# A change to a kernel

A Trainium2 kernel in raw Bass. Each change is traced through the code before it is run; then its result is given, and at the end why.

## The inputs

From the reference program:

~~~python
D_MODEL = 1024
BATCH = 1
SEQ = 256
DEPTH = 2
DEC_BATCH = 8
DEC_SEQ = 8
PAST_LEN = 2048
PAGE_SIZE = 128
N_MIXERS = 2
N_LAYERS_A = (DEPTH + 1) // 2
N_LAYERS_B = DEPTH // 2
A_HEADS = 8
A_KEY = 128
A_VAL = D_MODEL // A_HEADS
B_HEADS = 4
B_KEY = D_MODEL // 2 // B_HEADS
B_VAL = D_MODEL // B_HEADS
B_GATE_RANK = 16
B_GATE_NORMALIZER = 16.0
CHUNK = 16
MEM_LEN = 256
X_HEADS = 4
X_HEAD_DIM = D_MODEL // X_HEADS
N_EXPERTS = 16
N_GROUPS = 4
EXPERTS_PER_GROUP = N_EXPERTS // N_GROUPS
TOP_K = 2
D_EXPERT = 512
DN_ALPHA = (2 * DEPTH) ** 0.25
DN_BETA = (8 * DEPTH) ** -0.25
LN_EPS = 1e-5
RMS_EPS = 1e-6
A_IN = 2 * A_HEADS * A_KEY + A_HEADS * A_VAL + D_MODEL
B_IN = 2 * B_HEADS * B_KEY + B_HEADS * B_VAL + D_MODEL + B_GATE_RANK
kernel_name = "hgrn2_gla_memxattn_grouped_moe_step"
F32 = jnp.float32
_drawn_inputs = setup_inputs
def setup_inputs(seed: int = 0) -> dict:
    key = jax.random.key(seed)
    ks = iter(jax.random.split(key, 32))
    def nrm(shape, scale):
        return jax.random.normal(next(ks), shape, F32) * scale
    D = D_MODEL
    return {
        "x_prompt": nrm((BATCH, SEQ, D), 1.0),
        "x_sample": nrm((DEC_BATCH, DEC_SEQ, D), 1.0),
        "state_hgrn": nrm((N_LAYERS_A, DEC_BATCH, A_HEADS, A_KEY, A_VAL), 0.5),
        "state_gla": nrm((N_LAYERS_B, DEC_BATCH, B_HEADS, B_KEY, B_VAL), 1.0),
        "cache_mem_k": nrm((DEPTH, DEC_BATCH, MEM_LEN, X_HEADS, X_HEAD_DIM), 1.0),
        "cache_mem_v": nrm((DEPTH, DEC_BATCH, MEM_LEN, X_HEADS, X_HEAD_DIM), 1.0),
        "mem_prompt": nrm((BATCH, MEM_LEN, D), 1.0),
        "hgrn_w_in": nrm((N_LAYERS_A, D, A_IN), D ** -0.5),
        "hgrn_lb_logits": nrm((DEPTH + 1, A_HEADS * A_KEY), 0.1),
        "hgrn_norm_g": 1.0 + nrm((N_LAYERS_A, A_VAL), 0.02),
        "hgrn_w_out": nrm((N_LAYERS_A, A_HEADS * A_VAL, D), DN_BETA * (A_HEADS * A_VAL) ** -0.5),
        "gla_w_in": nrm((N_LAYERS_B, D, B_IN), D ** -0.5),
        "gla_w_gk2": nrm((N_LAYERS_B, B_GATE_RANK, B_HEADS * B_KEY), B_GATE_RANK ** -0.5),
        "gla_b_gk2": nrm((N_LAYERS_B, B_HEADS * B_KEY), 0.02),
        "gla_norm_g": 1.0 + nrm((N_LAYERS_B, B_VAL), 0.02),
        "gla_w_out": nrm((N_LAYERS_B, B_HEADS * B_VAL, D), DN_BETA * (B_HEADS * B_VAL) ** -0.5),
        "xattn_w_q": nrm((DEPTH, D, D), D ** -0.5),
        "xattn_w_kv": nrm((DEPTH, D, 2 * D), D ** -0.5),
        "xattn_w_o": nrm((DEPTH, D, D), DN_BETA * D ** -0.5),
        "router_w": nrm((D, N_EXPERTS), D ** -0.5),
        "router_bias": nrm((N_EXPERTS,), 0.01),
        "moe_w_gate": nrm((DEPTH, N_EXPERTS, D, D_EXPERT), D ** -0.5),
        "moe_w_up": nrm((DEPTH, N_EXPERTS, D, D_EXPERT), D ** -0.5),
        "moe_w_down": nrm((DEPTH, N_EXPERTS, D_EXPERT, D), DN_BETA * D_EXPERT ** -0.5),
        "ln_g": 1.0 + nrm((DEPTH, 3, D), 0.02),
        "ln_b": nrm((DEPTH, 3, D), 0.02),
    }
def setup_inputs(seed=0):
    import zlib
    import numpy as np
    out = dict(_drawn_inputs(seed))
    spreads = {}
    factors = {'hgrn_norm_g': 3.232, 'gla_b_gk2': 6.455, 'gla_norm_g': 8.0}
    for name, (base, spread) in spreads.items():
        noise = np.random.default_rng([zlib.crc32(name.encode()), seed]).standard_normal(out[name].shape)
        drawn = base * np.exp(spread * noise) if base else spread * noise
        out[name] = __import__('jax').numpy.asarray(drawn.astype(out[name].dtype))
    for name, factor in factors.items():
        out[name] = (out[name] * factor).astype(out[name].dtype)
    return out
~~~

## The kernel

This version passes the check below. Parts that the changes do not touch are left out, as marked.

~~~python
from contextlib import ExitStack
import concourse.bass as bass
from concourse import mybir
F32 = mybir.dt.float32
F32R = mybir.dt.float32r
I32 = mybir.dt.int32
U32 = mybir.dt.uint32
ACT = mybir.ActivationFunctionType
ALU = mybir.AluOpType
AX_X = mybir.AxisListType.X
P = 128
D = 1024
KT = D // P
LAYERS = 2
# ... lines 15 to 17 left out
TILES = 3
# ... lines 19 to 21 left out
XH = 4
EXPERTS, GROUPS, EPG = 16, 4, 4
F = 512
ALPHA = (2 * LAYERS) ** 0.25
LN_EPS, RMS_EPS = 1e-5, 1e-6
# ... lines 27 to 60 left out
def chunk_no(db):
    k = 2 * db
    for l in range(LAYERS):
# ... lines 64 to 108 left out
def live(t):
    return P if t < 2 else NT - 2 * P
# ... lines 111 to 114 left out
def decoder_step(nc, a):
    with ExitStack() as ctx:
        def sb(name, shape, dt=F32):
            return ctx.enter_context(nc.sbuf_tensor(name, shape, dt))
        def sem(name):
            return ctx.enter_context(nc.semaphore(name))
        with nc.sbuf_tensor("raw", [P, NR, 4, NB], F32) as raw:
            pass
        w_lo = sb("w_lo", [P, NR, 4, NB], F32R)
        with nc.sbuf_tensor("hi_raw", [P, NH, 4, NB], F32) as hi_raw:
            pass
        w_hi = sb("w_hi", [P, NH, 4, NB], F32R)
        x = sb("x", [P, TILES, D])
        xt_hi = sb("xt_hi", [P, KT, TILES * P], F32R)
        xt_lo = sb("xt_lo", [P, KT, TILES * P], F32R)
        ln_gb = sb("ln_gb", [P, 2, D])
# ... lines 131 to 136 stand in the diff
        mask_far = sb("mask_far", [P, P], U32)
        mask4 = sb("mask4", [P, 4])
        own_rows = sb("own_rows", [P, 32])
        mask8 = sb("mask8", [P, 64], U32)
        carry = sb("carry", [P, NT])
        lb_rows = sb("lb_rows", [P, 3, 8])
        lb = sb("lb", [P, 8])
        one_m_lb = sb("one_m_lb", [P, 8])
        lb_tmp = sb("lb_tmp", [P, 8])
        gain_a = sb("gain_a", [P, 1])
        gain_b = sb("gain_b", [P, 2])
        b_gk = sb("b_gk", [P, 4])
        w_gk = sb("w_gk", [16, 512])
        lr_hi = sb("lr_hi", [P, KT, 16], F32R)
        lr_lo = sb("lr_lo", [P, KT, 16], F32R)
        r_hi = sb("r_hi", [P, KT, EXPERTS], F32R)
        r_lo = sb("r_lo", [P, KT, EXPERTS], F32R)
        r_bias = sb("r_bias", [P, EXPERTS])
        g_base = sb("g_base", [P, GROUPS])
        e_rank = sb("e_rank", [P, EXPERTS])
        stats = sb("stats", [P, TILES, 12])
        mean_var = sb("mean_var", [P, TILES, 2])
        rstd = sb("rstd", [P, TILES])
        u_slot = sb("u_slot", [P, TILES])
        comb4 = sb("comb4", [P, TILES, EPG])
        n_last = sb("n_last", [1, 1], I32)
# ... lines 163 to 166 left out
        st_kv = stage("kv", {"mem": ([P, 2, D], F32), "out": ([P, 2, 2, NB], F32),
# ... lines 168 to 170 left out
        for l in range(LAYERS):
            H, V, VB, _ = mixer_shape(l)
            own = {"q": ([P, H, NT], F32), "k": ([P, H, NT], F32), "b": ([P, H, NT], F32), "e": ([P, 4, H, NT], F32),
                   "v": ([P, TILES, D], F32), "s0": ([P, 2 + l, SAMPLES, V], F32), "sq": ([P, VB, NT], F32), "y": ([P, VB, NT], F32),
# ... lines 175 to 197 left out
        st_att = stage("att", {
            "q": ([P, 8, PROMPT], F32), "qs": ([P, 8, SAMPLES, 32], F32), "kt": ([P, KT_SLOTS, 8, MEM], F32),
            "p": ([P, 4, XH, MEM], F32), "pt": ([P, 2, XH, PROMPT], F32), "pts": ([P, 2, 2, XH, P], F32), "rows": ([P, 2, D], F32),
            "mx": ([P, 4, XH], F32), "sum": ([P, 4, XH], F32), "rs": ([P, 4, XH], F32)})
        st_raw = stage("moe_in", {"raw": ([P, MR - NR, 4, NB], F32)})
        st_moe = stage("moe", {
            "lo": ([P, MR - NR, 4, NB], F32R), "hi": ([P, MH - NH, 4, NB], F32R),
            "xn_hi": ([P, TILES, D], F32R), "xn_lo": ([P, TILES, D], F32R), "xg": ([P, D], F32),
            "rt": ([EXPERTS, TILES * P], F32),
            "y_hi": ([P, D], F32R), "y_lo": ([P, D], F32R),
# ... lines 208 to 216 left out
        loaded = [sem(f"w_loaded{i}") for i in range(MR)]
        w_high = sem("w_high")
        w_low = sem("w_low")
        w_used = sem("w_used")
        evac = [sem("evac0"), sem("evac1")]
        xt_ps, xt_h, xt_l, xt_pad = sem("xt_ps"), sem("xt_h"), sem("xt_l"), sem("xt_pad")
        v_high = sem("v_high")
        consts_in, consts = sem("consts_in"), sem("consts")
        ident_made = sem("ident_made")
# ... lines 226 to 231 stand in the diff
        mx_sig, mx_fg, mx_ln, mx_scan = sem("mx_sig"), sem("mx_fg"), sem("mx_ln"), sem("mx_scan")
        mx_lr, mx_lrc, mx_z, mx_min = sem("mx_lr"), sem("mx_lrc"), sem("mx_z"), sem("mx_min")
        hd_t, hd_e, hd_tab, hd_kp, hd_qp = sem("hd_t"), sem("hd_e"), sem("hd_tab"), sem("hd_kp"), sem("hd_qp")
        hd_lev, hd_carry, hd_sc, hd_tr = sem("hd_lev"), sem("hd_carry"), sem("hd_sc"), sem("hd_tr")
        hd_sel, hd_kt, hd_u, hd_mid, hd_end = sem("hd_sel"), sem("hd_kt"), sem("hd_u"), sem("hd_mid"), sem("hd_end")
        hd_kh, hd_kl, hd_km, hd_vh, hd_vl = sem("hd_kh"), sem("hd_kl"), sem("hd_km"), sem("hd_vh"), sem("hd_vl")
        hd_in, hd_os, hd_sa = sem("hd_in"), sem("hd_os"), sem("hd_sa")
        hd_o, hd_us, hd_ss = sem("hd_o"), sem("hd_us"), sem("hd_ss")
        hd_sq, hd_og, hd_ms, hd_ln, hd_r = sem("hd_sq"), sem("hd_og"), sem("hd_ms"), sem("hd_ln"), sem("hd_r")
        hd_y, hd_hi, hd_fin = sem("hd_y"), sem("hd_hi"), sem("hd_fin")
        s0_in = [sem("s0_in0"), sem("s0_in1"), sem("s0_in2")]
        s0_out = [sem("s0_out0"), sem("s0_out1"), sem("s0_out2")]
        s_out = [sem("s_out0"), sem("s_out1")]
        at_z = sem("at_z")
        at_v = [sem(f"at_v{i}") for i in range(7)]
        at_tr, at_ka, at_kv = sem("at_tr"), sem("at_ka"), sem("at_kv")
        at_sc, at_max, at_exp, at_p = sem("at_sc"), sem("at_max"), sem("at_exp"), sem("at_p")
        at_vs, at_pt, at_pta, at_ptv, at_pv = sem("at_vs"), sem("at_pt"), sem("at_pta"), sem("at_ptv"), sem("at_pv")
        at_ona, at_onv, at_ot, at_oh, at_ol = sem("at_ona"), sem("at_onv"), sem("at_ot"), sem("at_oh"), sem("at_ol")
        rt_w, rt_c, rt_ps, rt_e, rt_g, rt_pos, rt_n, rt_comb = sem("rt_w"), sem("rt_c"), sem("rt_ps"), sem("rt_e"), sem("rt_g"), sem("rt_pos"), sem("rt_n"), sem("rt_comb")
        mo = [{k: sem(f"mo{l}_{k}") for k in (
            "xh", "xl", "side", "read", "p", "step", "xgh", "sil", "h", "t", "hth", "htl", "yh", "yl", "scaled")}
            for l in range(LAYERS)]
# ... lines 255 to 257 left out
        def lo_at(r):
            return w_lo[:, r] if r < NR else st_moe["lo"][:, r - NR]
# ... lines 260 to 263 left out
        def hi_at(r):
            return w_hi[:, r] if r < NH else st_moe["hi"][:, r - NH]
# ... lines 266 to 291 left out
        def _(sp):
            def load(k, groups, src, dst=None):
                l = 0 if k < CHUNKS0 else 1
                n = k - NR - keys_no(l)
                if k >= CHUNKS0 and k - CHUNKS0 < NR:
                    sp.wait_ge(w_used, at(CHUNKS0 - 7 + slot_of(k), groups, GCH))
                elif 0 <= n < BATCHES:
                    sp.wait_ge(at_tr, 4 * (BATCHES * l + n + 1))
                elif k >= NR:
                    sp.wait_ge(w_used, at(k - NR + 1, groups, GCH))
                sp.dma_start(raw[:, slot_of(k)] if dst is None else dst, src).then_inc(loaded[slot_of(k)], 16)
            def memory(l, kind, n):
                if n == 0:
                    for par in range(2):
                        sp.wait_ge(kv_out[par], 16 * KV_BLOCKS // 2)
                src = a["mem_k_prompt" if kind == "k" else "mem_v_prompt"][l, 0] if n == 0 else a["cache_mem_" + kind][l, n - 1]
                return src.rearrange("(p t) (u h) d -> p t u (h d)", p=P, u=2)
            def values(l, n):
                sp.dma_start(value_at(n).rearrange("p (t u) c -> p t u c", u=2), memory(l, "v", n)).then_inc(at_v[n if n < NH else n - 2], 16)
            def dense(first, last, groups):
                for k in range(first, last):
                    l = 0 if k < CHUNKS0 else 1
                    n = k - keys_no(l)
                    if 0 <= n < KV_CHUNKS:
# ... lines 316 to 322 left out
                        elif (kind, n) == ("v", 4):
                            sp.wait_ge(at_sc, 3 * l + 2)
                            values(l, 5)
                    else:
# ... lines 327 to 329 left out
                        if n == KV_CHUNKS + 1:
                            sp.wait_ge(at_sc, 3 * l + 3)
                            for n in range(6, BATCHES):
                                values(l, n)
            def group(l, base, groups, g, first):
                order = [4, 5, 6, 7, 0, 1, 2, 3] + list(range(MR, GCH)) if first else range(GCH)
                for j in order:
# ... lines 337 to 344 left out
                    if first and NR <= j < MR:
                        sp.wait_ge(at_ol, 4 * (l + 1))
                    elif first and j < NR:
                        sp.wait_ge(w_used, at(base - NR + j + 1, groups, GCH))
                    else:
                        sp.wait_ge(w_used, at(base + j - MR + 1, groups, GCH))
                    sp.dma_start(raw_at(j % MR), src).then_inc(loaded[j % MR], 16)
            sp.dma_start(st_kv["mem"][:, :, :], a["mem_prompt"][0].rearrange("(t p) c -> p t c", p=P)).then_inc(mem_in, 16)
# ... lines 353 to 355 left out
            sp.dma_start(x[:, 0:2, :], a["x_prompt"][0].rearrange("(t p) c -> p t c", p=P)).then_inc(x_in, 16)
            sp.dma_start(x[0:64, 2, :], a["x_sample"].rearrange("b t c -> (b t) c")).then_inc(x_in, 16)
            groups = None
            done = 3
            for l in range(LAYERS):
                H, V, VB, _ = mixer_shape(l)
# ... lines 362 to 365 left out
                def state_in(h):
                    n = 8 * l + h
                    if h >= 3:
                        sp.wait_ge(s0_out[h % 3], 16 * (states_no(l, h) - 1))
                    elif h == 2 and l == 0:
                        sp.wait_ge(hd_qp, 2)
                    sp.dma_start(m["states"][h % 3], s_in[:, h].rearrange("b k v -> k b v")).then_inc(s0_in[h % 3], 16)
                dense(done, in_end(l), groups)
                sp.wait_ge(mx_scan, 8 * l + H)
# ... lines 375 to 379 left out
                for h in range(H):
                    n = 8 * l + h
                    sp.wait_ge(hd_end, n + 1)
                    sp.dma_start(s_fin[h], m["st"][:, n % 2, V:2 * V]).then_inc(s_out[n % 2], 16)
                    sp.wait_ge(hd_ss, us_done(l, h + 1))
                    sp.dma_start(s_new[:, h].rearrange("b k v -> k b v"), m["states"][h % 3]).then_inc(s0_out[h % 3], 16)
                    if h + 3 < H:
                        state_in(h + 3)
                last = CHUNKS0 if l == 0 else CHUNKS1
                dense(done, last, groups)
                done = last
                group(l, last, 0 if groups is None else groups, 0, True)
                sp.wait_ge(rt_n, l + 1)
                nl = sp.value_load(n_last[0:1, 0:1], min_val=3, max_val=11)
                with sp.Fori(1, nl) as i:
# ... lines 395 to 400 stand in the diff
                sp.wait_ge(s0_out[b], 16 * states_all(1, b))
        @block.gpsimd
        def _(pool):
            steps = [0]
            def link(ins):
                steps[0] += 1
                ins.then_inc(pool_step, 1)
                pool.wait_ge(pool_step, steps[0])
# ... lines 409 to 417 left out
                     (w_gk[:, :], a["gla_w_gk2"][0]),
                     (w_lr[:, :, :], a["gla_w_in"][0][:, 3072:3088].rearrange("(k p) n -> p k n", p=P)),
                     (router[:, :, :], a["router_w"].rearrange("(k p) n -> p k n", p=P)),
                     (r_bias[:, :], a["router_bias"].partition_broadcast(P))]
            small += [(lb_rows[:, r, :], a["hgrn_lb_logits"][r].rearrange("(h p) -> p h", p=P)) for r in range(3)]
            with nc.allow_non_contiguous_dma(reason="a few hundred words, once"):
                for dst, src in small:
# ... lines 425 to 430 stand in the diff
            link(nc.gpsimd.iota(g_base[:], [[P, GROUPS]], base=1, channel_multiplier=0, allow_small_or_imprecise_dtypes=True))
            link(nc.gpsimd.iota(e_rank[:], [[-1, EXPERTS]], base=EXPERTS, channel_multiplier=0, allow_small_or_imprecise_dtypes=True))
            link(nc.gpsimd.memset(mask_f[:], 1.0))
            view = mask_f[:].rearrange("p (c i) -> p c i", i=CH)
            select(view, 0.0, 0, [[CH, P // CH], [1, CH]], -1)
            select(view, 0.0, 0, [[-CH, P // CH], [0, CH]], 1)
            link(nc.gpsimd.tensor_copy(mask_near[:], mask_f[:]))
# ... lines 438 to 452 left out
            for c in range(4):
                rows = slice(32 * c, 32 * c + 32)
                link(nc.gpsimd.tensor_copy(mask4[rows, :], mask_f[rows, 4 * c:4 * c + 4]))
                link(nc.gpsimd.tensor_copy(own_rows[rows, 8 * c:8 * c + 8], ident[rows, 40 * c:40 * c + 8]))
# ... lines 457 to 462 left out
            def load_ln(q):
                if q:
                    pool.wait_ge(ln_done, TILES * q)
                pool.dma_start(ln_gb[:, 0, :], a["ln_g"][q // 3, q % 3].partition_broadcast(P)).then_inc(ln_in, 16)
                pool.dma_start(ln_gb[:, 1, :], a["ln_b"][q // 3, q % 3].partition_broadcast(P)).then_inc(ln_in, 16)
# ... lines 468 to 538 left out
            for l in range(LAYERS):
                H, V, VB, _ = mixer_shape(l)
# ... lines 541 to 556 left out
                    if h + 1 < H:
                        head_mask(l, h + 1)
                pool.wait_ge(hd_fin, l * 8 + H)
                for par in range(2):
                    pool.wait_ge(s_out[par], 16 * (4 * l + H // 2))
                for b in range(3):
                    pool.wait_ge(s0_out[b], 16 * states_all(l, b))
# ... lines 564 to 574 stand in the diff
            def split(k, groups):
                r = slot_of(k)
                act.wait_ge(loaded[r], at(16 * loads_of(k), groups, 16 * GCH // MR))
                for l in range(LAYERS):
                    if k in (in_end(l) + 1, in_end(l) + 2):
                        act.wait_ge(hd_us, us_done(l, mixer_shape(l)[0]))
# ... lines 581 to 586 left out
                nc.scalar.activation(hi_at(hi_slot(k)), raw_at(r), ACT.Copy).then_inc(w_high, 1)
            def split_expert(l, j, g, first):
# ... lines 589 to 591 left out
                nc.scalar.activation(hi_at(j % MH), raw_at(j % MR), ACT.Copy).then_inc(w_high, 1)
# ... lines 593 to 599 left out
                return nc.scalar.activation(out, ins, func, **kw)
            def transposed(u, tiles):
                for kt in range(KT):
                    act.wait_ge(xt_ps, 8 * u + kt + 1)
                    nc.scalar.activation(xt_hi[:, kt, 0:tiles * P], ps[:, kt % 4, 0:tiles * P], ACT.Copy).then_inc(xt_h, 1)
            def tile_rstd(q, t):
# ... lines 606 to 611 stand in the diff
                n = live(t)
                per = NB // n
                for half in range(KT // per):
                    act.wait_ge(xt_ps, turns(u, t) + half + 1)
                    nc.scalar.activation(xt_hi[:, per * half:per * (half + 1), t * P:t * P + n],
                                         ps[:, (0, 2, 7)[t] + half, :].rearrange("p (k s) -> p k s", s=n), ACT.Copy).then_inc(xt_h, 1)
            def layer_norm(q, u, moe=False):
                def rows_hi(t):
                    act.wait_ge(ln_done, TILES * q + t + 1)
                    nc.scalar.activation(st_moe["xn_hi"][:, t, :], x[:, t, :], ACT.Copy).then_inc(mo[q // 3]["xh"], 1)
                tile_rstd(q, 0)
                tile_rstd(q, 1)
                if u:
                    turned(u, 0)
                if moe:
                    rows_hi(0)
                tile_rstd(q, 2)
                if u:
                    turned(u, 1)
                    turned(u, 2)
                if moe:
                    rows_hi(1)
                    rows_hi(2)
            def gate_exps(l, c):
# ... lines 636 to 640 left out
                nc.scalar.activation(e[:, 1, hs, :], e[:, 0, hs, :], ACT.Exp, scale=-gs)
                nc.scalar.activation(e[:, 3, hs, :], e[:, 3, hs, :], ACT.Exp, scale=gs)
                nc.scalar.activation(e[:, 2, hs, :], b, ACT.Exp, scale=gs)
                nc.scalar.activation(e[:, 0, hs, :], e[:, 0, hs, :], ACT.Exp, scale=gs)
                nc.scalar.activation(m["dc"][:, hs, 0:NCH], b[:, :, CH - 1:PROMPT:CH], ACT.Exp, scale=gs)
                nc.scalar.activation(m["dc"][:, hs, NCH:NCH + 8], b[:, :, PROMPT + 7:NT:8], ACT.Exp, scale=gs).then_inc(hd_e, 1)
            def head_keys(l, h):
                m, n = st_mix[l], l * 8 + h
                act.wait_ge(hd_tr, n + 1)
                nc.scalar.activation(m["kt"][:, n % 2], ps[:, 2, 0:PROMPT], ACT.Copy).then_inc(hd_kt, 1)
                if h:
                    act.wait_ge(hd_km, n)
                nc.scalar.activation(high_low_keys(l)[0:96], ps[0:96, 2, PROMPT:2 * PROMPT].rearrange("p (f k) -> p f k", f=2), ACT.Copy).then_inc(hd_kh, 1)
            def head_rows(l, h):
                V, m, n = mixer_shape(l)[1], st_mix[l], l * 8 + h
                act.wait_ge(hd_in, n + 1)
                nc.scalar.activation(m["os"][:, 0], ps[:, 5, 0:2 * V], ACT.Copy).then_inc(hd_os, 1)
            def head_mid(l, h):
# ... lines 659 to 662 left out
                nc.scalar.activation(m["st"][:, n % 2, 0:V], ps[:, 3, 0:V], ACT.Copy).then_inc(hd_mid, 1)
            def head_square(l, h):
# ... lines 665 to 670 left out
                nc.scalar.activation(m["sq"][:], ps[:, b0:b0 + VB, 0:NT], ACT.Square).then_inc(hd_sq, 1)
            def head_norm(l, h):
# ... lines 673 to 677 left out
                nc.scalar.activation(m["rn"][:], ps[:, 4, 0:NT], ACT.Ln, bias=eps[:, 0:1], scale=1.0 / V).then_inc(hd_ln, 1)
                act.wait_ge(hd_ln, n + 1)
                nc.scalar.activation(m["rn"][:], m["rn"][:], ACT.Exp, scale=-0.5).then_inc(hd_r, 1)
                act.wait_ge(hd_y, n + 1)
                nc.scalar.activation(xt_hi[:, h * VB:(h + 1) * VB, 0:NT], m["y"][:], ACT.Copy).then_inc(hd_hi, 1)
# ... lines 683 to 685 left out
            for db in range(KV_BLOCKS):
# ... lines 687 to 689 left out
                block_out(db, None, st_kv["out"][:, par], ps[:, 4 * par:4 * par + 2, :], ACT.Copy).then_inc(evac[par], 1)
            transposed(1, TILES)
            act.wait_ge(consts_in, 160)
            nc.scalar.activation(lr_hi[:], w_lr[:], ACT.Copy)
            nc.scalar.activation(r_hi[:], router[:], ACT.Copy).then_inc(rt_w, 1)
            act.wait_ge(consts, 4)
            nc.scalar.activation(lb_rows[:], lb_rows[:], ACT.Exp).then_inc(consts, 1)
            groups = None
            for l in range(LAYERS):
# ... lines 699 to 703 left out
                if l == 1:
                    act.wait_ge(mx_lr, 1)
                    nc.scalar.activation(m["lr_t"], ps[0:16, 7, 0:NT], ACT.Copy).then_inc(mx_lrc, 1)
                    for hh in range(4):
                        act.wait_ge(mx_z, hh + 1)
                        nc.scalar.activation(m["b"][:, hh, :], ps[:, 4 + hh, 0:NT], ACT.Abs, bias=b_gk[:, hh:hh + 1]).then_inc(mx_lrc, 1)
                    act.wait_ge(mx_lrc, 5)
                    nc.scalar.activation(m["b"][:], m["b"][:], ACT.Exp, scale=-1.0).then_inc(mx_lrc, 1)
                    act.wait_ge(mx_lrc, 6)
                    nc.scalar.activation(m["b"][:], m["b"][:], ACT.Ln, bias=1.0).then_inc(mx_ln, 1)
                for nb in range(IN_BLOCKS[l]):
# ... lines 715 to 724 left out
                    elif kind == "v":
                        if l == 0 and c == 0:
                            for f in range(2):
                                act.wait_ge(mx_fg, f + 1)
                                nc.scalar.activation(m["b"][:, 4 * f:4 * f + 4, :], m["b"][:, 4 * f:4 * f + 4, :], ACT.Ln).then_inc(mx_ln, 1)
                        elif l == 0:
                            gate_exps(0, 0)
                        block_out(db, groups, m["v"][:, 0:2, c * NB:(c + 1) * NB], ps[:, 4 * par:4 * par + 2, :], ACT.Copy)
                        nc.scalar.activation(m["v"][64:P, 2, c * NB:(c + 1) * NB], ps[0:64, 4 * par + 2, :], ACT.Copy).then_inc(v_high, 1)
# ... lines 734 to 739 left out
                    else:
                        if kind == "q":
                            gate_exps(1, 0)
                        block_out(db, groups, m[kind][:], four, ACT.Copy,
                                  scale=float(P) ** -0.5 if kind == "q" else 1.0).then_inc(evac[par], 1)
# ... lines 745 to 762 left out
                for c in range(2):
# ... lines 764 to 766 left out
                    nc.scalar.activation(t_["qs"][:, 4 * c:4 * c + 4, :, 0:8], ps[:, b4:b4 + 4, PROMPT:NT].rearrange("p c (b i) -> p c b i", b=8),
                                         ACT.Copy).then_inc(evac[d2 % 2], 1)
                def keys_out(n):
                    for s in (0, 2):
# ... lines 771 to 773 left out
                        nc.scalar.activation(t_["kt"][:, n % KT_SLOTS, 2 * s:2 * s + 2, :], ps[:, key_bank(n, s), :].rearrange("p (b m) -> p b m", b=2),
                                             ACT.Copy).then_inc(at_ka, 1)
                def exps(t, banks):
                    act.wait_ge(at_max, 4 * l + t + 1)
                    s = ps[:, banks:banks + 2, :].rearrange("p a (b m) -> p (a b) m", b=2)
                    for hh in range(XH):
                        ins = nc.scalar.activation(t_["p"][:, t, hh, :], s[:, hh, :], ACT.Exp,
                                                   bias=t_["mx"][:, t, hh:hh + 1], scale=float(D // XH) ** -0.5,
                                                   accum_out=t_["sum"][:, t, hh:hh + 1])
                    ins.then_inc(at_exp, 1)
                def prompt_pt(r):
                    act.wait_ge(at_pt, 8 * l + r + 1)
                    nc.scalar.activation(t_["pt"][:, r % 2, :, (r // 2) * P:(r // 2 + 1) * P],
                                         ps[:, (0, 1, 6, 7)[r], :].rearrange("p (h q) -> p h q", h=XH), ACT.Copy).then_inc(at_pta, 1)
                def samples_pt(r):
                    act.wait_ge(at_pt, 8 * l + 4 + 2 * r + 1)
                    nc.scalar.activation(t_["pts"][:, r, 0], ps[:, 6 - 2 * r, :].rearrange("p (h s) -> p h s", h=XH), ACT.Copy).then_inc(at_pta, 1)
                def rows_out(r):
# ... lines 792 to 795 left out
                    nc.scalar.activation(t_["rows"][:, r, 0:NB], ps[:, 6 - 2 * r, :], ACT.Copy).then_inc(at_ona, 1)
                def rows_back(r):
                    act.wait_ge(at_ot, 2 * l + r + 1)
                    nc.scalar.activation(xt_hi[:, :, PROMPT + 32 * r:PROMPT + 32 * r + 32].rearrange("p k (b i) -> p k b i", b=4),
                                         ps[:, 2 - 2 * r:4 - 2 * r, :].rearrange("p a (k b i) -> p (a k) b i", k=4, b=4)[:, :, :, 0:8],
                                         ACT.Copy).then_inc(at_oh, 1)
# ... lines 802 to 815 left out
                for c in range(2):
                    act.wait_ge(at_pv, 2 * l + c + 1)
                    nc.scalar.activation(xt_hi[:, 4 * c:4 * c + 4, 0:PROMPT], ps[:, 2 - 2 * c:4 - 2 * c, :].rearrange("p a (b q) -> p (a b) q", b=2),
                                         ACT.Copy).then_inc(at_oh, 1)
# ... lines 820 to 831 left out
                layer_norm(3 * l + 1, 3 + 3 * l, True)
                m, s = st_moe, mo[l]
# ... lines 834 to 837 left out
                nc.scalar.activation(m["rt"][:], ps[0:EXPERTS, 4, 0:TILES * P], ACT.Copy).then_inc(rt_c, 1)
                act.wait_ge(rt_ps, 2 * l + 2)
                nc.scalar.activation(m["sc"][:].rearrange("p t e -> p (t e)"), ps[:, 5, 0:TILES * EXPERTS], ACT.Exp, scale=-1.0).then_inc(rt_e, 1)
                for j in range(2, MH):
                    split_expert(l, j, g0, True)
                def side(i, what, n, k, bank_no=7):
# ... lines 844 to 847 left out
                    if what == "cw":
                        nc.scalar.activation(m["cw"][:], bank[:, 0:EPG], ACT.Copy).then_inc(s["read"], 1)
                    elif what == "pt":
                        nc.scalar.activation(m["pick_t"][:], bank[:, 0:TILES * P], ACT.Copy).then_inc(s["read"], 1)
                    elif what == "g":
                        nc.scalar.activation(m["xg"][:, n * NB:(n + 1) * NB], bank, ACT.Copy).then_inc(s["read"], 1)
                    else:
                        nc.scalar.activation(xt_hi[:, 4 * n:4 * n + 4, 0:P], bank.rearrange("p (k s) -> p k s", k=4), ACT.Copy).then_inc(s["xgh"], 1)
                def sums_out(g):
                    act.wait_ge(w_used, at(base, g, GCH))
                    nc.scalar.activation(m["y_hi"][:].rearrange("p (a c) -> p a c", a=2), ps[:, 4:6, :], ACT.Copy).then_inc(s["yh"], 1)
                def visit(i, first, last_one):
# ... lines 860 to 863 left out
                    for j in range(GCH):
# ... lines 865 to 869 left out
                        if j in T_AFTER:
                            e = T_AFTER[j]
                            act.wait_ge(s["t"], i * EPG + e + 1)
                            nc.scalar.activation(m["ht_hi"][:, e % 2], ps[:, 6, :].rearrange("p (k s) -> p k s", k=4), ACT.Copy).then_inc(s["hth"], 1)
# ... lines 874 to 876 left out
                        if first and 4 <= j < 4 + TILES:
                            act.wait_ge(s["xl"], TILES)
                            nc.scalar.activation(x[:, j - 4, :], x[:, j - 4, :], ACT.Copy, scale=ALPHA).then_inc(s["scaled"], 1)
# ... lines 880 to 886 left out
                nl = act.value_load(n_last[0:1, 0:1], min_val=3, max_val=11)
                with act.Fori(1, nl) as i:
                    visit(i, False, False)
                visit(nl, False, True)
                groups = nl + 1 if groups is None else groups + nl + 1
                sums_out(groups)
                if l == 0:
                    for k in range(NH):
# ... lines 895 to 901 stand in the diff
            def link(ins):
                steps[0] += 1
                ins.then_inc(dve_step, 1)
                dve.wait_ge(dve_step, steps[0])
            def split(k, groups):
                dve.wait_ge(w_high, at(k + 1, groups, GCH))
                nc.vector.tensor_tensor(lo_at(slot_of(k)), raw_at(slot_of(k)), hi_at(hi_slot(k)).bitcast(F32), ALU.subtract).then_inc(w_low, 1)
# ... lines 909 to 923 left out
            def add_tile(db, t, c):
                n = live(t)
                cols = x[0:n, t, c * NB:(c + 1) * NB]
                ins = nc.vector.scalar_tensor_tensor(out=cols, in0=cols, scalar=ALPHA, in1=ps[0:n, 4 * (db % 2) + t, :],
                                                     op0=ALU.mult, op1=ALU.add)
                if t == 2:
                    link(ins)
                    ins = nc.vector.tensor_tensor(cols, cols, ps[64:P, 4 * (db % 2) + t, :], ALU.add)
# ... lines 932 to 934 left out
            def tile_stats(t, c):
                n = live(t)
                return nc.vector.bn_stats(stats[0:n, t, 6 * c:6 * c + 6], x[0:n, t, c * NB:(c + 1) * NB])
            def add_block(db, groups):
# ... lines 939 to 945 left out
                for t in range(TILES):
                    ins = tile_stats(t, 0)
                link(ins)
            def tile_norm(q, t):
                n = live(t)
                link(nc.vector.bn_aggr(mean_var[0:n, t, :], stats[0:n, t, :]))
                nc.vector.tensor_scalar(rstd[0:n, t:t + 1], mean_var[0:n, t, 1:2], LN_EPS, None, ALU.add).then_inc(ln_var, 1)
                dve.wait_ge(ln_in, 32 * (q + 1))
                xt = x[0:n, t, :]
                link(nc.vector.scalar_tensor_tensor(out=xt, in0=xt, scalar=mean_var[0:n, t, 0:1], in1=ln_gb[0:n, 0, :],
# ... lines 956 to 961 stand in the diff
                per = NB // n
                for half in range(KT // per):
                    dve.wait_ge(xt_h, turns(u, t) + half + 1)
                    hi = xt_hi[:, per * half:per * (half + 1), t * P:t * P + n]
                    nc.vector.tensor_tensor(xt_lo[:, per * half:per * (half + 1), t * P:t * P + n],
                                            ps[:, (0, 2, 7)[t] + half, :].rearrange("p (k s) -> p k s", s=n), hi.bitcast(F32), ALU.subtract).then_inc(xt_l, 1)
            def block_norm(db, groups, q, u):
                par = db % 2
                for t in range(TILES):
# ... lines 971 to 980 left out
                    link(tile_stats(t, 1))
                    tile_norm(q, t)
                    if t == 1:
                        turned(u, 0)
                turned(u, 1)
                turned(u, 2)
            def inverse(t):
                link(nc.vector.tensor_scalar(t, t, 1.0, None, ALU.add))
# ... lines 989 to 1006 left out
            link(nc.vector.tensor_tensor(lb_tmp[:], lb_rows[:, 0, :], lb_rows[:, 1, :], ALU.add))
            link(nc.vector.tensor_tensor(lb_tmp[:], lb_tmp[:], lb_rows[:, 2, :], ALU.add))
            link(nc.vector.reciprocal(lb_tmp[:], lb_tmp[:]))
            link(nc.vector.tensor_tensor(lb[:], lb_rows[:, 0, :], lb_tmp[:], ALU.mult))
            link(nc.vector.tensor_scalar(one_m_lb[:], lb[:], -1.0, 1.0, ALU.mult, ALU.add))
# ... lines 1012 to 1015 left out
            for l in range(LAYERS):
# ... lines 1017 to 1021 left out
                def scan(hh):
                    nc.vector.tensor_tensor_scan(m["b"][:, hh, :], carry[:], m["b"][:, hh, :], 0.0, ALU.mult, ALU.add).then_inc(mx_scan, 1)
# ... lines 1024 to 1042 left out
                if l == 1:
                    for hh in range(4):
                        dve.wait_ge(mx_lrc, hh + 2)
                        ins = nc.vector.tensor_scalar(m["e"][:, 1, hh, :], ps[:, 4 + hh, 0:NT], b_gk[:, hh:hh + 1], 0.0, ALU.add, ALU.min)
# ... lines 1047 to 1049 left out
                    link(nc.vector.scalar_tensor_tensor(out=m["b"][:], in0=m["b"][:], scalar=-1.0, in1=m["e"][:, 1], op0=ALU.mult, op1=ALU.add))
# ... lines 1051 to 1053 left out
                for nb in range(IN_BLOCKS[l]):
# ... lines 1055 to 1076 left out
                    if kind == "f":
# ... lines 1078 to 1083 left out
                        nc.vector.tensor_scalar(m["k"][:, hs, :], m["b"][:, hs, :], -1.0, 1.0, ALU.mult, ALU.add).then_inc(mx_fg, 1)
                    if kind == "v":
                        dve.wait_ge(v_high, 2 * l + c + 1)
                        cols = m["v"][64:P, 2, c * NB:(c + 1) * NB]
                        nc.vector.tensor_tensor(cols, cols, ps[64:P, 4 * par + 2, :], ALU.add).then_inc(evac[par], 1)
# ... lines 1089 to 1125 left out
                def head_squares(h):
                    dve.wait_ge(hd_sq, 8 * l + h + 1)
                    nc.vector.tensor_tensor(m["sq"][:, 0], m["sq"][:, 0], m["sq"][:, 1], ALU.add).then_inc(hd_sa, 1)
# ... lines 1129 to 1138 left out
                def head_end(h):
# ... lines 1140 to 1144 left out
                    nc.vector.scalar_tensor_tensor(out=st[:, V:2 * V], in0=st[:, 0:V], scalar=m["d128"][:, h, 1:2],
                                                   in1=ps[:, 3, V:2 * V], op0=ALU.mult, op1=ALU.add).then_inc(hd_end, 1)
# ... lines 1147 to 1153 left out
                def head_out(h):
# ... lines 1155 to 1159 left out
                    rows = slice(h * VB, (h + 1) * VB)
                    nc.vector.tensor_tensor(xt_lo[:, rows, 0:NT], m["y"][:], xt_hi[:, rows, 0:NT].bitcast(F32), ALU.subtract)
                    nc.vector.tensor_tensor(xt_hi[:, rows, NT:TILES * P], m["y"][:, :, PROMPT:NT], xt_hi[:, rows, PROMPT:NT].bitcast(F32), ALU.subtract).then_inc(hd_fin, 1)
# ... lines 1163 to 1207 left out
                def row_max(t, banks, scored):
                    dve.wait_ge(at_sc, 3 * l + scored)
                    s = ps[:, banks:banks + 2, :].rearrange("p a (b m) -> p (a b) m", b=2)
                    link(nc.vector.tensor_reduce(t_["rs"][:, t, :], s, AX_X, ALU.max))
                    nc.vector.tensor_scalar(t_["mx"][:, t, :], t_["rs"][:, t, :], -float(D // XH) ** -0.5, None, ALU.mult).then_inc(at_max, 1)
                def normalise(t):
# ... lines 1214 to 1216 left out
                    nc.vector.tensor_tensor(pp, pp, t_["rs"][:, t, :].unsqueeze(2).to_broadcast([P, XH, MEM]), ALU.mult).then_inc(at_p, 1)
# ... lines 1218 to 1224 left out
                def rows_out(r):
# ... lines 1226 to 1229 left out
                    nc.vector.tensor_copy(t_["rows"][:, r, NB:D], ps[:, 7 - 2 * r, :]).then_inc(at_onv, 1)
# ... lines 1231 to 1283 left out
                link(V_.tensor_tensor(m["sel"][:], m["sc"][:], r_bias[:].unsqueeze(1).to_broadcast([P, TILES, EXPERTS]), ALU.add))
                sel = m["sel"][:].rearrange("p t (g e) -> p t g e", g=GROUPS)
                V_.tensor_tensor(m["pair"][:, :, :, 0:3], sel[:, :, :, 0:3], sel[:, :, :, 1:4], ALU.add)
                V_.tensor_tensor(m["pair"][:, :, :, 3:5], sel[:, :, :, 0:2], sel[:, :, :, 2:4], ALU.add)
                link(V_.tensor_tensor(m["pair"][:, :, :, 5:6], sel[:, :, :, 0:1], sel[:, :, :, 3:4], ALU.add))
# ... lines 1289 to 1302 left out
                link(V_.tensor_scalar(m["r1"][:], m["r1"][:], BIG, -BIG, ALU.mult, ALU.add))
                link(V_.tensor_tensor(m["sel"][:], m["sel"][:], m["r1"][:], ALU.add))
# ... lines 1305 to 1307 left out
                link(V_.tensor_tensor(m["p2"][:], m["pos"][:], m["p2"][:], ALU.add))
                link(V_.tensor_scalar(m["pos"][:], m["pos"][:], 256.0, 384.0, ALU.is_ge, ALU.mult))
                link(V_.tensor_tensor(m["p2"][:], m["p2"][:], m["pos"][:], ALU.add))
                link(V_.tensor_tensor(m["p2"][:], m["p2"][:], g_base[:].unsqueeze(1).to_broadcast([P, TILES, GROUPS]), ALU.add))
                link(V_.tensor_tensor(m["p2"][:], m["p2"][:], m["g"][:], ALU.mult))
                link(V_.tensor_reduce(u_slot[:], m["p2"][:], AX_X, ALU.add))
                link(V_.tensor_scalar(u_slot[:], u_slot[:], -1.0, None, ALU.add))
# ... lines 1315 to 1320 left out
                link(V_.tensor_tensor(m["mc"][:], m["mc"][:], m["mc2"][:], ALU.add))
                link(V_.tensor_scalar(m["mc"][:], m["mc"][:], float(GROUPS - 1), None, ALU.add))
# ... lines 1323 to 1325 left out
                V_.engine_nop().then_inc(s["read"], SKIPPED)
                dve.wait_ge(s["p"], 1)
                link(V_.tensor_scalar(u_slot[:], u_slot[:], -float(P), None, ALU.add))
                def side(i, what, n, k, bank_no=7):
                    bank = ps[:, bank_no, :]
                    if what == "s":
                        dve.wait_ge(s["side"], k)
                        rows = live(n // 2)
                        cols = x[0:rows, n // 2, (n % 2) * NB:(n % 2 + 1) * NB]
                        V_.tensor_tensor(cols, cols, bank[0:rows], ALU.add).then_inc(s["read"], 1)
                    elif what == "pt":
# ... lines 1337 to 1343 left out
                        V_.tensor_scalar(u_slot[:], u_slot[:], -float(P), None, ALU.add).then_inc(s["step"], 1)
                    elif what == "t":
                        dve.wait_ge(s["xgh"], 2 * i + n + 3)
                        V_.tensor_tensor(xt_lo[:, 4 * n:4 * n + 4, 0:P], bank.rearrange("p (k s) -> p k s", k=4),
                                         xt_hi[:, 4 * n:4 * n + 4, 0:P].bitcast(F32), ALU.subtract).then_inc(s["read"], 1)
# ... lines 1349 to 1379 left out
                link(V_.tensor_tensor(m["sel"][:], m["sel"][:], m["r1"][:], ALU.add))
                link(V_.tensor_reduce(m["gm"][:], m["sel"][:], AX_X, ALU.max))
                first_of(m["r3"][:], m["sel"][:], m["gm"][:], e_rank[:], EXPERTS)
                link(V_.tensor_tensor(m["r2"][:], m["r2"][:], m["r3"][:], ALU.add))
                link(V_.tensor_tensor(m["r2"][:], m["r2"][:], m["sc"][:], ALU.mult))
                link(V_.tensor_reduce(m["gm"][:], m["r2"][:], AX_X, ALU.add))
                link(V_.reciprocal(m["gm"][:], m["gm"][:]))
                link(V_.tensor_tensor(m["r2"][:], m["r2"][:], m["gm"][:].unsqueeze(2).to_broadcast([P, TILES, EXPERTS]), ALU.mult))
                for t in range(TILES):
                    ins = V_.tensor_reduce(comb4[:, t, :], m["r2"][:, t, :].rearrange("p (g e) -> p e g", g=GROUPS), AX_X, ALU.add)
# ... lines 1390 to 1395 left out
                nl = dve.value_load(n_last[0:1, 0:1], min_val=3, max_val=11)
                with dve.Fori(1, nl) as i:
                    visit(i, False, False)
                visit(nl, False, True)
                groups = nl + 1 if groups is None else groups + nl + 1
                sums_out(nl + 1)
# ... lines 1402 to 1412 stand in the diff
                    turned(4, 1)
                    turned(4, 2)
                    dve.wait_ge(xt_l, turns(4, 2) + 1)
                    samples_pad(xt_lo[:, :, PROMPT:NT].bitcast(F32))
                    for k in range(NH):
                        split(CHUNKS0 + k, groups)
                    splits[0] += NH
        @block.tensor
        def _(pe):
# ... lines 1422 to 1493 left out
            def keep_busy(count, bank):
                pe.wait_ge(rt_w, 1)
                rows = r_hi[:].rearrange("p k e -> p (k e)")
                for n in range(count):
                    mm(ps[:, bank, :].rearrange("p (a c) -> p a c", a=4), rows, rows.unsqueeze(1).to_broadcast([P, 4, P]), start=True, stop=True)
            def turn(q, u, t):
                pe.wait_ge(ln_done, TILES * q + t + 1)
                n = live(t)
# ... lines 1502 to 1580 left out
            def head_output(l, h):
                H, V, VB, _ = mixer_shape(l)
# ... lines 1583 to 1622 left out
            def head_mean(l, h):
                H, V, VB, _ = mixer_shape(l)
# ... lines 1625 to 1644 left out
            for l in range(LAYERS):
                H, V, VB, _ = mixer_shape(l)
# ... lines 1647 to 1695 left out
                def keys_in(n):
                    k = keys_no(l) + n
                    pe.wait_ge(loaded[slot_of(k)], at(16 * loads_of(k), groups, 16 * GCH // MR))
                    rows = raw[:, slot_of(k)].rearrange("p (t u) c -> p t (u c)", u=2)
# ... lines 1700 to 1743 left out
                def sample_values(r):
                    pe.wait_ge(at_pta, 4 * l + 2 + r + 1)
                    pe.wait_ge(at_ptv, 4 * l + 2 + r + 1)
                    rows = []
# ... lines 1748 to 1769 left out
                        ins = nc.tensor.transpose(ps[:, 2 - 2 * r + b8 // 4, (b8 % 4) * P:(b8 % 4 + 1) * P], t_["rows"][:, r, b8 * P:(b8 + 1) * P], ident[:])
# ... lines 1771 to 1781 left out
                rows = value_at(0).rearrange("p (t u) c -> p t (u c)", u=2)
# ... lines 1783 to 1818 left out
                def side(i, what, n, k, bank_no=7):
                    if bank_no == 7:
                        pe.wait_ge(s["read"], k - 1)
                    elif what == "t":
                        pe.wait_ge(s["read"], SKIPPED + n + 1)
# ... lines 1824 to 1844 left out
                            ins = nc.tensor.transpose(ps[:, bank_no, kc * P:(kc + 1) * P], m["xg"][:, n * NB + kc:(n + 1) * NB:4], ident[:])
                    ins.then_inc(s["side"], 1)
                def visit(i, first, last_one):
# ... lines 1848 to 1851 left out
                    for j, (what, e, half) in enumerate(MOE_ORDER):
# ... lines 1853 to 1861 left out
                        if first and j < 2:
                            pe.wait_ge(s["read"], SKIPPED + 3 + j)
# ... lines 1864 to 1890 left out
                nl = pe.value_load(n_last[0:1, 0:1], min_val=3, max_val=11)
# ... lines 1892 to 1924 left out
~~~

## The check

Each version is built for the chip and then run in the instruction-level simulator with its race detector on. The run must end, and the outputs must be finite and agree with the reference within bounds. A version can fail by a data race, a semaphore race, a deadlock, NaN or inf, wrong values, a read of memory that it has not written, or a refusal by the build. The simulator fills memory that was never written with NaN and refuses most reads of bytes that still belong to an earlier tile.

## Change 1, to the kernel above

~~~diff
--- before.py
+++ after.py
@@ -131,6 +131,7 @@
         ident = sb("ident", [P, P])
         ones = sb("ones", [P, P])
         eps = sb("eps", [P, 1])
+        ln_eps = sb("ln_eps", [P, 1])
         before = sb("before", [P, P])
         slot_no = sb("slot_no", [P, P])
         mask_near = sb("mask_near", [P, P], U32)
@@ -226,6 +227,7 @@
         mem_in, x_in, x_pad = sem("mem_in"), sem("x_in"), sem("x_pad")
         kv_out = [sem("kv_out0"), sem("kv_out1")]
         ln_tile = sem("ln_tile")
+        ln_mean = sem("ln_mean")
         ln_in, ln_var, ln_rstd, ln_done = sem("ln_in"), sem("ln_var"), sem("ln_rstd"), sem("ln_done")
         dve_step, act_step, pool_step = sem("dve_step"), sem("act_step"), sem("pool_step")
         y_out = sem("y_out")
@@ -395,6 +397,11 @@
                     group(l, last, i if groups is None else groups + i, i % GROUPS, False)
                 group(l, last, nl if groups is None else groups + nl, GROUPS - 1, False)
                 groups = nl + 1 if groups is None else groups + nl + 1
+            for t in range(TILES):
+                sp.wait_ge(ln_done, TILES * (3 * LAYERS - 1) + t + 1)
+                rows = a["y_prompt"][0, t * P:(t + 1) * P, :] if t < 2 else a["y_sample"].rearrange("b t c -> (b t) c")
+                sp.dma_start(rows, x[0:live(t), t, :]).then_inc(y_out, 16)
+            sp.wait_ge(y_out, 16 * TILES)
             for par in range(2):
                 sp.wait_ge(s_out[par], 16 * 6)
             for b in range(3):
@@ -425,6 +432,7 @@
                     pool.dma_start(dst, src).then_inc(consts_in, 16)
             nc.gpsimd.memset(ones[:], 1.0)
             nc.gpsimd.memset(eps[:], RMS_EPS)
+            nc.gpsimd.memset(ln_eps[:], LN_EPS)
             link(nc.gpsimd.memset(before[:], 1.0))
             select(before[:], 0.0, -1, [[1, P]], -1)
             link(nc.gpsimd.iota(slot_no[:], [[1, P]], base=0, channel_multiplier=0, allow_small_or_imprecise_dtypes=True))
@@ -564,11 +572,6 @@
                 nc.gpsimd.memset(st_att["qs"][:], 0.0).then_inc(at_z, 1)
                 load_ln(3 * l + 1)
                 load_ln(3 * l + 2)
-                if l == LAYERS - 1:
-                    pool.wait_ge(ln_done, TILES * 6)
-                    pool.dma_start(a["y_prompt"][0].rearrange("(t p) c -> p t c", p=P), x[:, 0:2, :]).then_inc(y_out, 16)
-                    pool.dma_start(a["y_sample"].rearrange("b t c -> (b t) c"), x[0:64, 2, :]).then_inc(y_out, 16)
-                    pool.wait_ge(y_out, 32)
         @block.scalar
         def _(act):
             splits = [0]
@@ -606,6 +609,18 @@
                 act.wait_ge(ln_var, TILES * q + t + 1)
                 rs = rstd[0:live(t), t:t + 1]
                 nc.scalar.activation(rs, rs, ACT.Ln).then_inc(act_step, 1)
+                act.wait_ge(act_step, TILES * q + t + 1)
+                nc.scalar.activation(rs, rs, ACT.Exp, scale=-0.5).then_inc(ln_rstd, 1)
+            def tile_sums(l, t, added):
+                n, q = live(t), 3 * l + 2
+                act.wait_ge(mo[l]["read"], added)
+                rows, aside = x[0:n, t, :], st_moe["h"][0:n].rearrange("p e f -> p (e f)")
+                nc.scalar.activation(aside, rows, ACT.Copy, scale=-1.0 / D, accum_out=mean_var[0:n, t, 0:1]).then_inc(ln_mean, 1)
+                act.wait_ge(ln_mean, TILES * l + t + 1)
+                nc.scalar.activation(aside, rows, ACT.Square, bias=mean_var[0:n, t, 0:1], accum_out=mean_var[0:n, t, 1:2]).then_inc(ln_var, 1)
+                act.wait_ge(ln_var, TILES * q + t + 1)
+                rs = rstd[0:n, t:t + 1]
+                nc.scalar.activation(rs, mean_var[0:n, t, 1:2], ACT.Ln, bias=ln_eps[0:n, 0:1], scale=1.0 / D).then_inc(act_step, 1)
                 act.wait_ge(act_step, TILES * q + t + 1)
                 nc.scalar.activation(rs, rs, ACT.Exp, scale=-0.5).then_inc(ln_rstd, 1)
             def turned(u, t):
@@ -895,7 +910,14 @@
                         split(CHUNKS0 + k, groups)
                     splits[0] += NH
                 nc.scalar.preload_act_table_set("natural_log_exp_and_others")
-                layer_norm(3 * l + 2, 4 if l == 0 else None)
+                tile_sums(l, 0, nl * 12 + 14)
+                tile_sums(l, 1, nl * 12 + 16)
+                if l == 0:
+                    turned(4, 0)
+                tile_sums(l, 2, nl * 12 + 18)
+                if l == 0:
+                    turned(4, 1)
+                    turned(4, 2)
         @block.vector
         def _(dve):
             splits, steps = [0], [0]
@@ -956,6 +978,18 @@
                                                     op0=ALU.subtract, op1=ALU.mult))
                 dve.wait_ge(ln_rstd, TILES * q + t + 1)
                 nc.vector.scalar_tensor_tensor(out=xt, in0=xt, scalar=rstd[0:n, t:t + 1], in1=ln_gb[0:n, 1, :],
+                                               op0=ALU.mult, op1=ALU.add).then_inc(ln_done, 1)
+            def tile_scale(l, t):
+                n, q = live(t), 3 * l + 2
+                dve.wait_ge(ln_in, 32 * (q + 1))
+                dve.wait_ge(ln_mean, TILES * l + t + 1)
+                if t:
+                    dve.wait_ge(ln_done, TILES * q + t)
+                aside = st_moe["xg"][0:n, :]
+                link(nc.vector.scalar_tensor_tensor(out=aside, in0=x[0:n, t, :], scalar=mean_var[0:n, t, 0:1], in1=ln_gb[0:n, 0, :],
+                                                    op0=ALU.add, op1=ALU.mult))
+                dve.wait_ge(ln_rstd, TILES * q + t + 1)
+                nc.vector.scalar_tensor_tensor(out=x[0:n, t, :], in0=aside, scalar=rstd[0:n, t:t + 1], in1=ln_gb[0:n, 1, :],
                                                op0=ALU.mult, op1=ALU.add).then_inc(ln_done, 1)
             def turned(u, t):
                 n = live(t)
@@ -1402,11 +1436,7 @@
                 for n in range(6):
                     side(0, "s", n, nl * 12 + 13 + n, (7, 6, 0, 1, 2, 3)[n])
                 for t in range(TILES):
-                    dve.wait_ge(s["read"], nl * 12 + 18)
-                    for c in range(2):
-                        ins = tile_stats(t, c)
-                    link(ins)
-                    tile_norm(3 * l + 2, t)
+                    tile_scale(l, t)
                     if t == 1 and l == 0:
                         turned(4, 0)
                 if l == 0:
~~~

### Trace

1. The hunks in order.
- H1: new SBUF tensor `ln_eps` [P, 1].
- H2: new semaphore `ln_mean`.
- H3: SP, after its layer loop, stores three tiles of `x`, one per `ln_done` count, and waits `y_out` at 48.
- H4: Pool memsets `ln_eps`.
- H5: Pool loses the final two stores, with their waits on `ln_done` and `y_out`.
- H6: ACT gains `tile_sums`; it reads `x` and writes `st_moe["h"]`, `mean_var` and `rstd`, incrementing `ln_mean`, `ln_var`, `act_step`, `ln_rstd`.
- H7: ACT replaces `layer_norm(3l+2)` by three `tile_sums`, with `turned(4, t)` for l = 0.
- H8: DVE gains `tile_scale`, using `st_moe["xg"]` as scratch.
- H9: DVE loses the `read` wait, `tile_stats`, `tile_norm`, and calls `tile_scale`.

2. Arithmetic. Copy with `scale=-1.0 / D` and `accum_out` into column 0 leaves the sum of -x/1024, which is -mean. Square with that bias computes (x - mean)^2 and its accumulator gives 1024·var in column 1. `ACT.Ln, bias=ln_eps, scale=1.0 / D` gives ln(var + 1e-5), and Exp with -0.5 gives rstd. `tile_scale` computes (x + (-mean))·g using `op0=ALU.add`, then ·rstd + b. The sign matches. The old form added LN_EPS in `tile_norm`; the new one adds it once, as bias. Trainium skill's page on ScalarE activation tables says the accumulator sums the fp32 results along the free dimension, so 1024 terms likely cost no visible precision.

3. Is `x` complete when ACT reads it? The DVE adds are `side(0, "s", n, nl * 12 + 13 + n, ...)`, n = 0 to 5, each incrementing `read`. The removed wait for all six was nl·12 + 18, so add n leaves nl·12 + 13 + n. Tile 0 takes n = 0, 1: count 14. Tile 1 takes n = 2, 3: 16. Tile 2: 18. ACT waits for exactly 14, 16, 18. With nl = 3 these are 50, 52, 54; with nl = 11 they are 146, 148, 150.

4. Can a different increment meet that wait, since ACT also increments `read`? For the final side with k = nl·12 + 13 in bank 7, PE has `pe.wait_ge(s["read"], k - 1)`, so the count is nl·12 + 12 before that side is even produced. The later increments are the six DVE adds, issued in order on a FIFO engine. Each wait names one increment.

5. ACT scratch `h`. Its shape stands in an omitted line; the rearrange wants three dimensions and 1024 words, and that part cannot be read off. Are old accesses finished? `sums_out` on ACT first waits `w_used` for every chunk of the last group, and the transposes of `h` precede the matmuls that consume them on PE. The writer of `h` precedes those transposes. Within ACT, Copy to Square on `aside` is separated by the `ln_mean` wait, and Square to the next tile's Copy by the `ln_var` wait. Both overwrites are ordered.

6. ACT read-after-write on small tensors. The Square bias reads column 0 after `act.wait_ge(ln_mean, TILES * l + t + 1)`: values 1, 2, 3 for l = 0 and 4, 5, 6 for l = 1. Ln reads column 1 after `ln_var` ≥ 3q + t + 1: 7, 8, 9 for q = 2 and 16, 17, 18 for q = 5. Exp follows `act_step` at the same numbers. Earlier DVE readers of `mean_var` and `rstd` belong to q = 3l+1, and ACT passed `ln_done` for all its tiles in `rows_hi`.

7. `ln_var` now has two incrementing engines. DVE supplies 1 to 6, ACT 7 to 9, DVE 10 to 15, ACT 16 to 18. ACT waited for 6 in `tile_rstd(1, 2)` before adding the seventh. DVE waits `ln_rstd` ≥ 9 in `tile_scale(0, 2)` before the tenth, and that follows ACT's own wait on 9. The same wait orders the next `bn_aggr` over `mean_var` after ACT's reads. No ambiguity arises.

8. DVE reads `x` without the removed `read` wait. Does a DVE read follow a DVE write unsafely? The Trainium skill's VectorE page warns that same-engine read-after-write needs a semaphore. `dve.wait_ge(ln_mean, TILES * l + t + 1)` supplies it: ACT increments that only after its `read` wait on the same tile's adds. The write back to `x` comes after `ln_rstd`, which follows both ACT reads of the tile.

9. DVE scratch `xg`. ACT's "g" side writes it and PE transposes it. DVE has waited in all six final sides for `side` up to nl·12 + 18, later on PE than any transpose of `xg`. Between the two new operations stands `link`. For t = 1 and 2, `dve.wait_ge(ln_done, TILES * q + t)` orders the new write after the previous tile's read. For t = 2 only rows 0:64 are touched, and the same rows are read.

10. `ln_gb`: `ln_in` ≥ 96 for q = 2 and 192 for q = 5. Pool's `load_ln(q)` waits `ln_done` ≥ 3q, so reloads follow the last use. The first operation, reading row 0, is linked before the one that increments `ln_done`.

11. Does the late use of stage memory collide with layer 1's mixer, which may overlay it? PE's turn of tile 2 waits `ln_done` = 9, the increment of the last DVE reader of `xg`; ACT's last write to `h` precedes `ln_rstd` 9, hence also that. The printed SP state loads come after waiting `mx_scan` 8·l + H, downstream of the input projection. Printed ACT and DVE writers of layer 1 wait on PE results fed by the turned tiles. Pool's opening lines for l = 1 are omitted, as is where the load of ln row 3 sits; no printed Pool write enters that window.

12. Deadlock. ACT order for l = 0: sums 0, sums 1, turned 0, sums 2, turned 1, turned 2. DVE order: scale 0, scale 1, turned 0, scale 2, turned 1, turned 2. PE turn 0 needs `ln_done` 7, which needs sums 0 only. Turned 0 on DVE needs ACT's turned 0, which needs xt_ps from that turn. Sums 2 needs `read` 18, issued before scale 0. Everything advances. PE's writes into banks 0 to 3 and 7 still follow the six side reads, as `ln_done` 7 comes after them on DVE and via ACT's `read` wait. Is every read covered on PSUM? Turn 0 writes banks 0 and 1, read by sides n = 2 and 3. `ln_done` 7 is signalled by a later DVE instruction on a strict FIFO, with linked work between, so those reads are complete. Turns 1 and 2 follow later counts still. No bank conflict.

13. `ln_eps`: the memset sits before linked Pool operations and long before the constants are signalled. The GPSIMD page says each core runs its share in order and an instruction completes when all eight have, so the signal of a later instruction covers the memset. ACT waits `consts` 4 early. It grows SBUF by one small column; the total cannot be formed here.

14. Outputs. SP waits `ln_done` 16, 17, 18 and stores tiles of 128, 128 and 64 rows. Tile 0's bytes receive no later write, and DVE works on other columns. `y_out` reaches 48 = 16·3 and only then is waited, so mixed partial increments do no harm. Pool no longer needs a wait, as no Pool load follows `load_ln(5)`.

15. Operands: `accum_out` and a [n, 1] bias on ACT are used by `exps`; both tensors are fp32 SBUF starting at partition 0. Square already runs in `head_square`, beside Ln and Exp in the norm.

16. Weighing: no failure was found. The riskiest new accesses are DVE's read of `x` without the old wait, closed by `dve.wait_ge(ln_mean, ...)`, and the scratch in `h` and `xg`, closed against earlier users by the `w_used` and `side` waits and from one use to the next by `ln_mean` and `ln_var` for `h`, `link` and `ln_done` for `xg`. What remains open is the unseen shape of `h` and Pool's unseen lines. The forecast is a pass.

Verdict before the run: it passes the check (chance of passing: 86 in 100).

### Result

The version passed the check.

## Why change 1 passed

A near version failed with a data race:

~~~text
RaceCondition: Single-core race (core 0)
WRITE(moe_xg) without proper synchronization with prior op READ(moe_xg) which is DVE instruction #622, but this WRITE is only synchronized with DVE instructions through #621.
Prior Instruction I-4740 : DVE TensorScalarPtr wait:S[ln_rstd]>=7 out=[dt.float32@x_set:[[3072, 128], [1, 1024]]] in=[dt.float32@moe_xg_set:[[1024, 128], [1, 1024]], dt.float32@rstd_set:[[3, 128], [1, 1]], dt.float32@ln_gb_set+1024:[[2048, 128], [1, 1024]]] op0=AluOpType.mult reverse0=False op1=AluOpType.add reverse1=False apply_transpose=False is_tensor_scalar_addr=False is_scalar_tensor_tensor=True is_tensor_tensor_scan=False negate_second_output=False  update:S[ln_done]++1
[cut]
~~~

From that version to this one:

~~~diff
--- before.py
+++ after.py
@@ -984,4 +984,6 @@
                 dve.wait_ge(ln_in, 32 * (q + 1))
                 dve.wait_ge(ln_mean, TILES * l + t + 1)
+                if t:
+                    dve.wait_ge(ln_done, TILES * q + t)
                 aside = st_moe["xg"][0:n, :]
                 link(nc.vector.scalar_tensor_tensor(out=aside, in0=x[0:n, t, :], scalar=mean_var[0:n, t, 0:1], in1=ln_gb[0:n, 0, :],
~~~

The change reuses one scratch region, `aside = st_moe["xg"][0:n, :]`, for all three tiles. The second operation of tile t reads it, and the first operation of tile t+1 overwrites it. `link` orders only the first operation. The second signals `ln_done`, so the next overwrite needs a wait on that count: `if t: dve.wait_ge(ln_done, TILES * q + t)`.

The near version lacks exactly that line. Its message names DVE instruction #622 as the prior reader of `moe_xg`. That instruction has `wait:S[ln_rstd]>=7` and `S[ln_done]++1`, which fits q = 2, t = 0: 3·2 + 0 + 1 = 7. The later WRITE was synchronized only through #621, likely the linked first operation of tile 0. The WRITE itself is not named; it is likely the first operation of tile 1. In the passing version that operation waits for `ln_done` ≥ 7, which is #622's own increment. Tile 2 waits for 8.

The deciding rule comes from the message: queue order on DVE does not clear an overwrite of bytes that an earlier DVE instruction reads. The Trainium skill's VectorE page measures only the read-after-write case.

The read of `x` is kept right separately. ACT waits for nl·12 + 14, 16 and 18 before raising `ln_mean`, and DVE waits on `ln_mean`.

On a chip. No chip run of this version is shown, and a pass in the simulator leaves that open.

The trace in hindsight. The forecast was right. Step 9 decided it: it names the `xg` reuse and the `ln_done` wait that closes it. Step 8 closes the `x` read.

Step 12 is false where it says the bank reads are covered "via ACT's `read` wait". Before `ln_rstd` 7, ACT waits only for nl·12 + 14, which covers sides n = 0 and 1. Banks 0 and 1 are read by sides 2 and 3, at counts nl·12 + 15 and 16. Only the DVE ordering named beside it covers them.

Steps 5, 11 and 13 rest partly on left-out lines: the shape of `h`, the stage overlay with Pool's opening lines, and where `consts` is signalled. The pass settles these for the simulator only.

To carry over. When a per-tile DVE sequence is given one shared scratch buffer, check that a wait that covers the previous tile's last reader, or an explicit drain, stands before the next tile's first write, not merely a link after an earlier operation.
